# A change to a kernel

A Trainium2 kernel in Tile. Each change is traced through the code before it is run; then its result is given, and at the end why.

## The inputs

From the reference program:

~~~python
D_MODEL = 1024
BATCH = 1
SEQ = 512
DEPTH = 2
CHUNK = 64
Q_BLOCK = 128
MLA_HEADS = 8
Q_LORA = 384
KV_LORA = 256
QK_NOPE = 64
QK_ROPE = 32
V_HEAD = 64
ROPE_THETA = 10000.0
MLSTM_HEADS = 8
MLSTM_HEAD_DIM = 64
MLSTM_W = MLSTM_HEADS * MLSTM_HEAD_DIM
MLSTM_CONV = 4
D_FF = 2816
FFN_CONV = 3
MLA_W = MLA_HEADS * V_HEAD
IN_SIZES = (Q_LORA, KV_LORA, QK_ROPE,
            MLSTM_W, MLSTM_W, MLSTM_W, MLSTM_W,
            MLSTM_HEADS, MLSTM_HEADS,
            D_MODEL, D_MODEL)
IN_COLS = sum(IN_SIZES)
CTX_LEN = 256
GRID_W = 64
N_MIXERS = 2
N_HEADS = 16
N_KV_HEADS = 4
HEAD_DIM = D_MODEL // N_HEADS
KV_GROUP = N_HEADS // N_KV_HEADS
ROPE_PAIRS_PER_AXIS = HEAD_DIM // 4
CONV_WIDTH = 31
CONV_PAD = CONV_WIDTH // 2
D_FF_2 = (((8 * D_MODEL + 2) // 3 + 255) // 256) * 256
N_CONV_LAYERS = (DEPTH + N_MIXERS - 1) // N_MIXERS
N_ATTN_LAYERS = DEPTH // N_MIXERS
N_MOD = 6
EPS = 1e-6
_drawn_inputs = setup_inputs
def setup_inputs(seed=0):
    out = dict(first_inputs(seed))
    for name, value in second_inputs(seed + 1).items():
        if name != "x":
            out[name + "_2"] = value
    return out
def setup_inputs(seed=0):
    import zlib
    import numpy as np
    out = dict(_drawn_inputs(seed))
    spreads = {}
    factors = {'norm_mix_w': 8.0,
     'q_norm_w': 8.0,
     'kv_norm_w': 8.0,
     'mlstm_conv_b': 43.517,
     'mlstm_head_norm_w': 8.0,
     'norm_ffn_w': 5.924,
     'ffn_conv_b': 6.013,
     'final_norm_w': 2.758,
     'conv_b_pw1_2': 27.241,
     'conv_b_dw_2': 8.0,
     'conv_ln_g_2': 13.242,
     'conv_ln_b_2': 64.0,
     'conv_b_pw2_2': 54.486,
     'attn_q_g_2': 8.0,
     'attn_k_g_2': 8.0,
     'b_mod_2': 3.123}
    for name, (base, spread) in spreads.items():
        noise = np.random.default_rng([zlib.crc32(name.encode()), seed]).standard_normal(out[name].shape)
        drawn = base * np.exp(spread * noise) if base else spread * noise
        out[name] = __import__('jax').numpy.asarray(drawn.astype(out[name].dtype))
    for name, factor in factors.items():
        out[name] = (out[name] * factor).astype(out[name].dtype)
    return out
~~~

## The kernel

This version passes the check below. Parts that the changes do not touch are left out, as marked.

~~~python
from contextlib import ExitStack
import numpy as np
import concourse.bass as bass
import concourse.tile as tile
from concourse import mybir
F32 = mybir.dt.float32
F32R = mybir.dt.float32r
I32 = mybir.dt.int32
AF = mybir.ActivationFunctionType
ALU = mybir.AluOpType
AX = mybir.AxisListType
PSUM = bass.MemoryType.PSUM
DRAM = bass.MemoryType.DRAM
D = 1024
T = 512
TC = 256
KD = 8
FF = 2816
EPS = 1e-6
NEG = -1e30
_CONST = {}
def _constants():
    parts = []
    def put(name, a):
        a = np.asarray(a, np.float32)
        assert a.shape[0] == 128
        a = a.reshape(128, -1)
        o = sum(p.shape[1] for p in parts)
        _CONST[name] = (o, a.shape[1])
        parts.append(a)
# ... lines 31 to 46 left out
CONSTS = _constants()
class Stream:
    def __init__(self, n, c):
        self.n = n
        self.c = c
        self.x = None
        self.xd = None
        self.halves = [slice(i, i + 256) for i in range(0, n, 256)]
class Squares:
    def __init__(self, net, st, pe=False):
        self.net = net
        self.st = st
        self.pe = pe
        self.begun = set()
        self.count = {}
        self.psum = {}
        self.done = {}
        self.acc = None if pe else net.st(st, "acc", "acc")
    def ones(self, pt, src, n, first, last):
        g = n // 128
        m = 128 // g
        for i in range(g):
            self.net.nc.tensor.matmul(
                pt[m * i:m * i + m], lhsT=self.net.ones[:, :m], rhs=src[:, i * 128:(i + 1) * 128], start=first, stop=last,
            )
    def add(self, sl, src, square=True):
        nc = self.net.nc
        w = sl.stop - sl.start
        if self.pe:
            c = self.count.get(sl.start, 0)
            if c == 0:
                self.psum[sl.start] = self.net.ps(128, "nrm", "nm")
            sq = src
            if square:
# ... lines 81 to 93 left out
    def total(self, sl):
        if self.pe:
            return self.psum[sl.start]
        blocks = range(sl.start, sl.stop, 128)
        pt = self.net.ps(2 * len(blocks), "nrm", "nm")
        for i, b in enumerate(blocks):
            self.net.nc.tensor.matmul(
                pt[:, 2 * i:2 * i + 2], lhsT=self.acc[:, b:b + 128], rhs=self.net.ones[:, 0:2], start=True, stop=True,
            )
        return pt
class Net:
    HP = 300
    def __init__(self, tc, a, out, stop=None):
        self.tc = tc
        self.nc = tc.nc
        self.a = a
        self.out = out
        self.stop = stop
        self.fillers = []
        self.npsum = 0
        self.dual = False
    def pool(self, stack, name, reuse="tile", **kw):
        return stack.enter_context(self.tc.tile_pool(name=name, bufs=1, reuse_waits=reuse, **kw))
    def open_tags(self, pool, tags):
        self.tag_pool.update({t: (pool, b) for t, b in tags.items()})
    def t(self, tag, name, shape=(128, 512), dt=F32):
        pool, bufs = self.tag_pool[tag]
        return pool.tile(list(shape), dt, name=name, tag=tag, bufs=bufs)
    def st(self, st, tag, name, dt=F32):
        return self.t(tag + st.c, name, (128, st.n), dt)
    def psum(self, **tags):
        self.pstack.close()
        self.npsum += 1
        self.pbufs = tags
        self.pp = self.pool(self.pstack, f"ps{self.npsum}", space=PSUM)
    def ps(self, n=512, name="pt", tag="pt"):
        return self.pp.tile([128, n], F32, name=name, tag=tag, bufs=self.pbufs[tag])
    def tiny(self, shape, name, bufs=6, dt=F32):
        return self.tp.tile(list(shape), dt, name=name, tag=name, bufs=bufs)
    def split(self, src, hi, lo):
        nc = self.nc
        nc.scalar.copy(hi, src)
        nc.vector.tensor_tensor(lo, src, hi.bitcast(F32), ALU.subtract)
    def spill(self, t, name):
        d = self.dp.tile(list(t.shape), F32, name=name)
        self.nc.sync.dma_start(out=d, in_=t)
        return d
    def reload(self, d, t):
        self.nc.sync.dma_start(out=t, in_=d)
        return t
    def load_x(self, st, k, sl, tag):
        t = self.t(tag, "xr", (128, sl.stop - sl.start))
        self.nc.sync.dma_start(out=t, in_=st.xd[k][:, sl])
        return t
    def spill_x(self, st, name):
        st.xd = [self.spill(t, f"{name}_{k}") for k, t in enumerate(st.x)]
    def wraw(self, src, k0, nk, c0, n, hp=None):
        t = self.wp.tile([128, nk, n], F32, name="wraw", tag="raw", bufs=self.nraw)
        with self.tc.high_priority(offset=self.HP if hp is None else hp):
            self.nc.sync.dma_start(
                out=t, in_=src[k0 * 128:(k0 + nk) * 128, c0:c0 + n].rearrange("(k p) n -> p k n", p=128)
            )
        return t
    def wsplit(self, raw, nk, n):
        hi = self.wp.tile([128, nk, n], F32R, name="whi", tag="whi", bufs=self.nw)
        lo = self.wp.tile([128, nk, n], F32R, name="wlo", tag="wlo", bufs=self.nw)
        with self.tc.high_priority(offset=self.HP):
            self.split(raw, hi, lo)
        return hi, lo
    def mm3(self, out, quads, first=True, last=True):
        n = len(quads)
        for i, (sh, sl, mh, ml) in enumerate(quads):
            for j, (x, y) in enumerate(((sh, mh), (sh, ml), (sl, mh))):
                self.nc.tensor.matmul(
                    out, lhsT=x, rhs=y,
                    start=first and i == 0 and j == 0, stop=last and i == n - 1 and j == 2,
                )
    def cols(self, src, k0, nk, c0, ncols, key=lambda m: m, raws=()):
        units = []
        for i, c in enumerate(range(0, ncols, 256)):
            w = min(256, ncols - c)
            box = list(raws[i:i + 1])
            def raw(c=c, w=w, box=box):
                if not box:
                    box.append(self.wraw(src, k0, nk, c0 + c, w))
                return box[0]
            for j in range(0, w, 128):
                units.append((
                    key((c + j) // 128),
                    lambda raw=raw, j=j: self.wsplit(raw()[:, :, j:j + 128], nk, 128),
                ))
        return units
    def mm(self, unit, act, sl, out, m=128):
        hi, lo = unit
        self.mm3(out, [(hi[:, k, :m], lo[:, k, :m], h[:, sl], l[:, sl]) for k, (h, l) in enumerate(zip(*act))])
    def outs(self, count, acts):
        res = [[] for _ in range(count)]
        for t, act in enumerate(acts):
            n = act[0][0].shape[-1]
            for j in range(count):
                if t == 0:
                    res[j].append(self.ps(n))
                else:
                    if j % 2 == 0:
                        pair = self.ps(n * min(2, count - j), "pq", "pq")
                    res[j].append(pair[:, n * (j % 2):n * (j % 2) + n])
        return res
# ... lines 201 to 211 left out
                        pt = self.ps(sl.stop - sl.start, "pt")
# ... lines 213 to 230 left out
    def fill(self, n=1):
        while n and self.fillers:
            try:
                next(self.fillers[0])
                n -= 1
            except StopIteration:
                self.fillers.pop(0)
    def finish(self, gen):
        while any(g is gen for g in self.fillers):
            self.fill()
    def setup(self, stack):
        nc, a = self.nc, self.a
        self.kp = self.pool(stack, "const")
        self.tp = self.pool(stack, "tiny")
        self.wp = self.pool(stack, "w")
        self.dp = self.pool(stack, "dram", reuse="pool", space=DRAM)
        self.gstack = stack.enter_context(ExitStack())
        self.gpool = self.pool(self.gstack, "psg", space=PSUM)
        self.pstack = stack.enter_context(ExitStack())
        self.psum(pt=6, nm=1)
        self.tag_pool = {}
        self.nraw = 2
        self.nw = 4
        cst = self.kp.tile([128, CONSTS.shape[1]], F32, name="cst")
        nc.sync.dma_start(out=cst, in_=a["consts"])
        self.k = {n: cst[:, o:o + w] for n, (o, w) in _CONST.items()}
        self.ident = self.k["ident"]
        self.ones = self.kp.tile([128, 128], F32, name="ones")
        nc.vector.memset(self.ones, 1.0)
        self.eps = self.kp.tile([128, 1], F32, name="eps")
        nc.vector.memset(self.eps, EPS)
    def vectors(self):
        nc, a = self.nc, self.a
        rows = []
        v1 = lambda ap: ap.rearrange("(r p) -> r p", p=128)
        def add(name, ap, n):
            rows.append((name, ap, n))
        add("c", a["c"].rearrange("b (r p) -> (b r) p", p=128), 8)
        add("c2", a["c_2"].rearrange("b (r p) -> (b r) p", p=128), 8)
        add("cc2", v1(a["c_ctx_2"]), 8)
        for l in range(2):
            add(f"ada_b{l}", v1(a["ada_b"][l]), 48)
            add(f"nmix{l}", v1(a["norm_mix_w"][l]), 8)
            add(f"qn{l}", v1(a["q_norm_w"][l]), 3)
            add(f"kvn{l}", v1(a["kv_norm_w"][l]), 2)
            add(f"mcw{l}", a["mlstm_conv_w"][l].rearrange("j (r p) -> (j r) p", p=128), 32)
            add(f"mcb{l}", v1(a["mlstm_conv_b"][l]), 8)
            add(f"hn{l}", v1(a["mlstm_head_norm_w"][l]), 4)
            add(f"nffn{l}", v1(a["norm_ffn_w"][l]), 8)
            add(f"fcw{l}", a["ffn_conv_w"][l].rearrange("j (r p) -> (j r) p", p=128), 132)
            add(f"fcb{l}", v1(a["ffn_conv_b"][l]), 44)
        add("fin", v1(a["final_norm_w"]), 8)
        for l in range(2):
            add(f"b_mod{l}", v1(a["b_mod_2"][l]), 48)
            add(f"ng{l}", a["norm_g_2"][l].rearrange("j (r p) -> (j r) p", p=128), 32)
        add("bpw1", v1(a["conv_b_pw1_2"][0]), 16)
        add("bdw", v1(a["conv_b_dw_2"][0]), 8)
        add("dww", a["conv_w_dw_2"][0].rearrange("j (r p) -> (j r) p", p=128), 248)
        add("lng", v1(a["conv_ln_g_2"][0]), 8)
        add("lnb", v1(a["conv_ln_b_2"][0]), 8)
        add("bpw2", v1(a["conv_b_pw2_2"][0]), 8)
        total = sum(n for _, _, n in rows)
        ng = -(-total // 128)
        vec = self.kp.tile([128, ng * 128], F32, name="vec")
        self.v = {}
        o = 0
        pieces = [[] for _ in range(ng)]
        for name, ap, n in rows:
            self.v[name] = vec[:, o:o + n]
            done = 0
            while done < n:
                g, r = divmod(o + done, 128)
                step = min(n - done, 128 - r)
                pieces[g].append((r, step, ap[done:done + step]))
                done += step
            o += n
        def load(g, tag=None):
            if tag:
                stage = self.t(tag, "vstage", (128, 128))
            else:
                stage = self.tp.tile([128, 128], F32, name="vstage", tag="scr", bufs=2)
            used = 0
            for r, step, ap in pieces[g]:
                nc.scalar.dma_start(out=stage[r:r + step], in_=ap)
                used = r + step
            pt = self.ps(128, "vt", "nm")
            nc.tensor.transpose(pt[:, :used], stage[:used], self.ident[:used, :used])
            nc.vector.tensor_copy(vec[:, g * 128:g * 128 + used], pt[:, :used])
        def rest(tag):
            for g in range(1, ng):
                load(g, tag)
                yield
        load(0)
        return rest
    def load_tokens(self, src, st, tag, acc, stage=None):
        nc = self.nc
        st.x = [self.st(st, tag, f"x{k}") for k in range(KD)]
        for tb in range(st.n // 128):
            if stage:
                t = self.t(stage, "xin", (128, D))
            else:
                t = self.wp.tile([128, D], F32, name="xin", tag="raw", bufs=self.nraw)
            nc.sync.dma_start(out=t, in_=src[tb * 128:(tb + 1) * 128, :])
            for q in range(2):
                pt = self.ps(512, "xt")
                for j in range(4):
                    nc.tensor.transpose(pt[:, j * 128:(j + 1) * 128], t[:, (q * 4 + j) * 128:(q * 4 + j + 1) * 128], self.ident)
                for j in range(4):
                    dst = st.x[q * 4 + j][:, tb * 128:(tb + 1) * 128]
                    if j % 2:
                        nc.scalar.copy(dst, pt[:, j * 128:(j + 1) * 128])
                    else:
                        nc.vector.tensor_copy(dst, pt[:, j * 128:(j + 1) * 128])
            if tb % 2:
                sl = slice(tb * 128 - 128, tb * 128 + 128)
                for k in range(KD):
                    acc.add(sl, st.x[k][:, sl])
                acc.done[sl.start] = self.rstd(acc, sl, D)
    def silu_cols(self, names):
        nc = self.nc
        t = self.kp.tile([128, KD, 32], F32, name="cs")
        nc.vector.memset(t, 0.0)
        for i, n in enumerate(names):
            nc.scalar.activation(t[:, :, i], self.v[n], AF.Silu)
        return t
    def gemv(self, src, bias, outs, sections, tag="gv"):
        nc = self.nc
        for s in sections:
            pt = self.gpool.tile([128, 256], F32, name="gv", tag="gv", bufs=1)
            for k in range(KD):
                for i in range(2):
                    w = self.t(tag + "w", "gvw")
                    c = s * 1024 + i * 512
                    nc.sync.dma_start(out=w, in_=src[k * 128:(k + 1) * 128, c:c + 512])
                    for j in range(2):
                        b = 64 * i + 32 * j
                        nc.tensor.matmul(
                            pt[b:b + 32], lhsT=self.cs[:, k], rhs=w[:, j * 256:(j + 1) * 256], start=k == 0, stop=k == KD - 1,
                        )
                yield
            e = self.t("s", "gve", (128, 256))
            nc.scalar.copy(e, pt)
            tr = self.gpool.tile([128, 256], F32, name="gt", tag="gv", bufs=1)
            for c in range(2):
                nc.tensor.transpose(tr[:, c * 128:(c + 1) * 128], e[:, c * 128:(c + 1) * 128], self.ident)
            trv = tr.rearrange("p (c j r) -> p j c r", c=2, j=4)
            for i, o in outs.items():
                nc.vector.tensor_tensor(
                    o[s].rearrange("p (j c) -> p j c", j=4), trv[:, :, :, i],
                    bias[:, s * 8:(s + 1) * 8].rearrange("p (j c) -> p j c", j=4), ALU.add,
                )
    def gemv1(self, src, bias, out, sections, tag="gv", width=512):
        nc = self.nc
        g = width // 128
        for s in sections:
            for c0 in range(0, 1024, width):
                acc = self.t(tag + "a", "gva", (128, width))
                for k in range(KD):
                    w = self.t(tag + "w", "gvw", (128, width))
                    c = s * 1024 + c0
                    nc.sync.dma_start(out=w, in_=src[k * 128:(k + 1) * 128, c:c + width])
                    if k == 0:
                        nc.vector.tensor_scalar(acc, w, self.cs[:, 0, 0:1], None, ALU.mult)
                    else:
                        nc.vector.scalar_tensor_tensor(acc, w, self.cs[:, k, 0:1], acc, ALU.mult, ALU.add)
                    if k % 2 or width == 1024:
                        yield
                if width == 1024:
                    pt = self.ps(2 * g, "gv")
                else:
                    pt = self.gpool.tile([128, 2 * g], F32, name="gv", tag="gv", bufs=1)
                for j in range(g):
                    nc.tensor.matmul(
                        pt[:, 2 * j:2 * j + 2], lhsT=acc[:, j * 128:(j + 1) * 128], rhs=self.ones[:, 0:2], start=True, stop=True,
                    )
                m = slice(c0 // 128, c0 // 128 + g)
                nc.vector.tensor_tensor(
                    out[s][:, m], pt.rearrange("p (j t) -> p j t", t=2)[:, :, 0], bias[:, s * 8:(s + 1) * 8][:, m], ALU.add,
                )
    def mod_tiles(self, name):
        return [self.kp.tile([128, 8], F32, name=f"{name}{s}") for s in range(6)]
    def start_gemv(self, g):
        self.fillers.append(g)
        return g
    def scale_cols(self, sc, w, name):
        t = self.tiny([128, KD], name, bufs=2)
        self.nc.vector.scalar_tensor_tensor(t, sc, 1.0, w, ALU.add, ALU.mult)
        return t
    def rstd(self, acc, sl, width):
        nc = self.nc
        if sl.start in acc.done:
            return acc.done[sl.start]
        pt = acc.total(sl)
        w = pt.shape[-1]
        r = self.tiny([128, 128], "rsm", bufs=2)[:, :w]
        nc.scalar.activation(r, pt, AF.Sqrt, bias=self.eps, scale=1.0 / width)
        nc.vector.reciprocal(r, r)
        return self.spread(acc.st, r, slice(0, sl.stop - sl.start), sl.stop - sl.start)
    def spread(self, st, r, sl, total):
        n = sl.stop - sl.start
        pb = self.ps(n, "nrb", "nm")
        rows = r.shape[-1] == 128
        m = 128 * 128 // total
        for i in range(n // 128):
            b = i + sl.start // 128
            if rows:
                lhsT, rhs = self.ident[:, m * b:m * b + 1].to_broadcast([128, 128]), r
            else:
                lhsT, rhs = r[:, 2 * b:2 * b + 1].to_broadcast([128, 128]), self.ident
            self.nc.tensor.matmul(pb[:, i * 128:(i + 1) * 128], lhsT=lhsT, rhs=rhs, start=True, stop=True)
        rb = self.t("s" + st.c, "rb", (128, n))
        self.nc.scalar.copy(rb, pb)
        return rb
    def new_h(self, st, tag="h"):
        h = [self.st(st, tag, "h", F32R) for _ in range(2 * KD)]
        return h[0::2], h[1::2]
    def norm_part(self, st, h, acc, sl, a, b):
        nc = self.nc
        r = self.rstd(acc, sl, D)
        w = sl.stop - sl.start
        for k in range(KD):
            u = self.t("s" + st.c, "u", (128, w))
            hi, lo = h[0][k][:, sl], h[1][k][:, sl]
            nc.vector.scalar_tensor_tensor(u, st.x[k][:, sl], a[:, k:k + 1], r, ALU.mult, ALU.mult)
            nc.scalar.activation(hi, u, AF.Identity, bias=b[:, k:k + 1])
            nc.vector.scalar_tensor_tensor(lo, u, b[:, k:k + 1], hi.bitcast(F32), ALU.add, ALU.subtract)
    def norm(self, st, acc, a, b):
        h, step = self.normer(st, a, b)
        for sl in st.halves:
            step(sl, acc)
        return h
    def normer(self, st, a, b):
        h = []
        def step(sl, acc):
            if not h:
                h.extend(self.new_h(st))
            self.norm_part(st, h, acc, sl, a, b)
        return h, step
    def attn_out(self, yp, sums, tag="y"):
        nc = self.nc
        inv = self.tiny([128, 2, 4], "sinv", bufs=2)
        nc.vector.reciprocal(inv, sums)
        rb = self.ps(512, "rb", "b")
        for b in range(4):
            for e in range(2):
                nc.tensor.matmul(
                    rb[64 * e:64 * e + 64, b * 128:(b + 1) * 128], lhsT=inv[:, e, b:b + 1].to_broadcast([128, 64]),
                    rhs=self.ident, start=True, stop=True,
                )
        y = self.t("yt", "y")
        nc.scalar.copy(y, rb)
        nc.vector.tensor_tensor(y, yp, y, ALU.mult)
        hi = self.t(tag, "yh", dt=F32R)
        lo = self.t(tag, "yl", dt=F32R)
        self.split(y, hi, lo)
        return hi, lo
class First(Net):
    def run(self, st, late):
        nc, a = self.nc, self.a
        rstack, gstack, mstack = ExitStack(), ExitStack(), ExitStack()
        self.open_tags(self.pool(rstack, "xf", side="right"), dict(x=8, f=8))
        self.open_tags(self.pool(gstack, "gv", side="right"), dict(gva=1, gvw=3))
        sstack = ExitStack()
        self.open_tags(self.pool(sstack, "first", side="right"), dict(gsa=2, gsw=9))
        acc = Squares(self, st, pe=True)
        self.load_tokens(a["x"][0], st, "x", acc, "gsw")
        self.cs = self.silu_cols(["c", "c2", "cc2"])
        mods = [self.mod_tiles(f"mod{l}") for l in range(2)]
        ada = (lambda sec: self.gemv(a["ada_w"][0], self.v["ada_b0"], {0: mods[0]}, sec),
               lambda sec: self.gemv1(a["ada_w"][1], self.v["ada_b1"], mods[1], sec))
        raws = []
        for k, _ in enumerate(zip(
            self.gemv1(a["ada_w"][0], self.v["ada_b0"], mods[0], (1,), "gs", 1024),
            self.gemv(a["ada_w"][0], self.v["ada_b0"], {0: mods[0]}, (0,), "gs"),
            strict=True,
        )):
            if k in (4, 5):
                raws.append(self.wraw(a["w_in"][0], 0, KD, 256 * len(raws), 256, 0))
        sstack.close()
        self.fillers.append(late("p"))
        self.open_tags(self.pool(mstack, "mix", side="right"), dict(yt=1, g=2, qT=4, p=3, kv8=2, kT=4))
        self.pos_tables()
        gen = [self.start_gemv(ada[0]((2, 3, 4, 5))), self.start_gemv(ada[1](range(6)))]
        self.second_gemv()
        self.kT = [[self.t("kT", f"kT{i}{j}", (96, 512), F32R) for j in range(2)] for i in range(2)]
        mix = lambda l: (self.scale_cols(mods[l][1], self.v[f"nmix{l}"], "acol"), mods[l][0])
        ffn = lambda l: (self.scale_cols(mods[l][4], self.v[f"nffn{l}"], "acol"), mods[l][3])
        h = self.norm(st, acc, *mix(0))
        if self.stop == "norm":
            st.x = [t.bitcast(F32) for t in h[0]]
        for l in range(2):
            if self.stop != "norm":
                h = self.mixer(l, st, h, mods[l][2], gen[l], lambda: self.normer(st, *ffn(l)), () if l else raws)
            if self.stop in ("norm", f"mixer{l}"):
                mstack.close()
                gstack.close()
                return rstack
            if l:
                mstack.close()
            else:
                self.finish(gen[1])
            nxt, step = self.final_normer(st) if l else self.normer(st, *mix(1))
            self.ffn(l, st, h, mods[l][5], step, self.open_ctx if l else None)
            h = nxt
            if self.stop == f"ffn{l}":
                if l == 0:
                    mstack.close()
                gstack.close()
                return rstack
        gstack.close()
        self.spill_x(st, "x1")
        self.h0 = h
        return rstack
    def final_normer(self, st):
        nc = self.nc
        cols = self.mod_cols(0, 0, 0)
        sq = Squares(self, st, pe=True)
        h, step = self.normer(st, *cols)
        def final(sl, acc):
            r = self.rstd(acc, sl, D)
            for k in range(KD):
                x = st.x[k][:, sl]
                nc.vector.scalar_tensor_tensor(x, x, self.v["fin"][:, k:k + 1], r, ALU.mult, ALU.mult)
                sq.add(sl, x)
            step(sl, sq)
        return h, final
    def start2(self, st, late):
        rstack, gstack = ExitStack(), ExitStack()
        self.open_tags(self.pool(rstack, "xf", side="right"), dict(x=8, f=8))
        self.open_tags(self.pool(gstack, "gv", side="right"), dict(gvw=3))
        for _ in late("s"):
            pass
        self.cs = self.silu_cols(["c", "c2", "cc2"])
        self.second_gemv()
        acc = Squares(self, st)
        self.load_tokens(self.a["x"][0], st, "x", acc)
        self.wide_psum()
        self.open_ctx()
        gstack.close()
        self.h0 = self.norm(st, acc, *self.mod_cols(0, 0, 0))
        self.spill_x(st, "x1")
        return rstack
    def wide_psum(self):
        for g in self.gen2:
            self.finish(g)
        self.pstack.close()
        self.gstack.close()
        self.psum(pt=4, pq=2, nm=2)
    def second_gemv(self):
        a = self.a
        self.mods2 = [[self.mod_tiles(f"m2{l}x"), self.mod_tiles(f"m2{l}c")] for l in range(2)]
        self.gen2 = [self.start_gemv(self.gemv(a["w_mod_2"][l], self.v[f"b_mod{l}"], {1: self.mods2[l][0], 2: self.mods2[l][1]}, range(6)))
                     for l in range(2)]
    def mod_cols(self, l, j, t):
        m = self.mods2[l][t]
        i = 0 if j == 0 else 3
        return self.scale_cols(m[i + 1], self.norm_g(l, 2 * j), f"acol{t}"), m[i]
    def norm_g(self, l, j):
        return self.v[f"ng{l}"][:, 8 * j:8 * j + 8]
    def pos_tables(self):
        nc, a = self.nc, self.a
        pi = self.kp.tile([128, 4], I32, name="posi")
        nc.scalar.dma_start(out=pi, in_=a["positions"].rearrange("o (b p) -> p (o b)", p=128))
        pf = self.kp.tile([128, 4], F32, name="posf")
        nc.vector.tensor_copy(pf, pi)
        ang = self.kp.tile([128, 4, 16], F32, name="ang")
        n = self.kp.tile([128, 4, 16], F32, name="angn")
        for b in range(4):
            nc.vector.tensor_scalar(ang[:, b], self.k["inv"], pf[:, b:b + 1], None, ALU.mult)
        magic = float(1.5 * 2 ** 23)
        tp = 2 * np.pi
        c1 = 6.28125
        c2 = float(np.round((tp - c1) * 2 ** 20) / 2 ** 20)
        c3 = float(np.float32(tp - c1 - c2))
        nc.vector.tensor_scalar(n, ang, float(1 / tp), magic, ALU.mult, ALU.add)
        nc.vector.tensor_scalar(n, n, magic, None, ALU.subtract)
        for c in (c1, c2, c3):
            nc.vector.scalar_tensor_tensor(ang, n, -c, ang, ALU.mult, ALU.add)
        self.sin = self.kp.tile([128, 4, 16], F32, name="sin")
        self.cos = self.kp.tile([128, 4, 16], F32, name="cos")
        nc.scalar.activation(self.sin, ang, AF.Sin)
        nc.scalar.activation(self.cos, ang, AF.Sin, scale=0.5)
        nc.vector.tensor_tensor(self.cos, self.cos, self.cos, ALU.mult)
        nc.vector.tensor_scalar(self.cos, self.cos, -2.0, 1.0, ALU.mult, ALU.add)
    def rope(self, x, heads, tb=None):
        nc = self.nc
        bs = slice(0, 4) if tb is None else slice(tb, tb + 1)
        nb = bs.stop - bs.start
        x1, x2 = x[:, :, :, 0:16], x[:, :, :, 16:32]
        shp = [128, nb, heads, 16]
        cos = self.cos[:, bs, None, :].to_broadcast(shp)
        sin = self.sin[:, bs, None, :].to_broadcast(shp)
        t = self.tiny([128, 4] + shp[1:], "scr", bufs=2)
        nc.vector.tensor_tensor(t[:, 0], x1, cos, ALU.mult)
        nc.gpsimd.tensor_tensor(t[:, 1], x2, sin, ALU.mult)
        nc.vector.tensor_tensor(t[:, 2], x2, cos, ALU.mult)
        nc.gpsimd.tensor_tensor(t[:, 3], x1, sin, ALU.mult)
        nc.vector.tensor_tensor(x1, t[:, 0], t[:, 1], ALU.subtract)
        nc.vector.tensor_tensor(x2, t[:, 2], t[:, 3], ALU.add)
    def mixer(self, l, st, h, gate, gen, nxt, raws):
        nc, a = self.nc, self.a
        hh, hl = h
        w_in = a["w_in"][l]
        acts = [h]
        self.spill_x(st, f"xd{l}")
        parts = [(0, sl) for sl in st.halves]
        cq, ckv, acc = [], [], {}
        def ev_c(lst, nm, wname, tag):
            def f(m, t, sl, pt):
                sq = self.t("s", "sq")
                nc.scalar.activation(sq, pt, AF.Square)
                if m:
                    nc.vector.tensor_tensor(sq, sq, acc[nm], ALU.add)
                acc[nm] = sq
                w = self.v[f"{wname}{l}"][:, m:m + 1]
                hi = self.t(tag, nm + "h", dt=F32R)
                lo = self.t(tag, nm + "l", dt=F32R)
                nc.scalar.activation(hi, pt, AF.Copy, scale=w)
                nc.vector.scalar_tensor_tensor(lo, pt, w, hi.bitcast(F32), ALU.mult, ALU.subtract)
                lst.append((hi, lo))
            return f
        rst = {}
        def rms_tok(nm, width, scale):
            pt = self.ps(8, "st", "nm")
            for tb in range(4):
                nc.tensor.matmul(
                    pt[:, 2 * tb:2 * tb + 2], lhsT=acc[nm][:, tb * 128:(tb + 1) * 128], rhs=self.ones[:, 0:2],
                    start=True, stop=True,
                )
            r = self.tiny([128, 8], "r" + nm, bufs=2)
            nc.scalar.activation(r, pt, AF.Sqrt, bias=self.eps, scale=1.0 / width)
            nc.vector.reciprocal(r, r)
            if scale is not None:
                nc.vector.tensor_scalar(r, r, scale, None, ALU.mult)
            rst[nm] = r
        ev_q, ev_k = ev_c(cq, "cq", "qn", "f"), ev_c(ckv, "ck", "kvn", "y")
        self.gemm(
            self.cols(w_in, 0, KD, 0, 640, raws=raws), acts,
            lambda m, *r: ev_q(m, *r) if m < 3 else ev_k(m - 3, *r), parts, lead=4,
        )
        rms_tok("cq", 384, float(96 ** -0.5))
        rms_tok("ck", 256, None)
        raw = self.wp.tile([128, KD, 96], F32, name="wmisc", tag="raw", bufs=self.nraw)
        with self.tc.high_priority(offset=self.HP):
            for o, c0 in ((0, 640), (32, 2720), (64, 2728)):
                nc.sync.dma_start(out=raw[:, :, o:o + 32], in_=w_in[:, c0:c0 + 32].rearrange("(k p) n -> p k n", p=128))
        unit = self.wsplit(raw, KD, 96)
        misc = self.ps()
        self.mm(unit, h, slice(0, T), misc[:96], m=96)
        krt = self.t("p", "krt", (32, 512))
        nc.scalar.copy(krt, misc[0:32])
        gb = self.tiny([8, 2], "gateb", bufs=2)
        nc.scalar.dma_start(out=gb, in_=a["mlstm_gate_b"][l].rearrange("(g h) -> h g", g=2))
        gates = []
        for i in range(2):
            r = self.t("s", "grow", (8, 512))
            nc.scalar.activation(r, misc[32 + 32 * i:40 + 32 * i], AF.Identity, bias=gb[:, i:i + 1])
            gates.append(self.spill(r, f"grow{l}{i}"))
        pt = self.ps(128, "krp", "nm")
        for tb in range(4):
            nc.tensor.transpose(pt[:, tb * 32:(tb + 1) * 32], krt[:, tb * 128:(tb + 1) * 128], self.ident[:32, :32])
        krk = self.t("p", "krk", (128, 4, 1, 32))
        nc.scalar.copy(krk.rearrange("p b o r -> p (b o r)"), pt)
        self.rope(krk, 1)
        pt = self.ps(512, "krp", "nm")
        for tb in range(4):
            nc.tensor.transpose(pt[:32, tb * 128:(tb + 1) * 128], krk[:, tb, 0, :], self.ident)
        krs = self.t("p", "krs", (96, 512))
        nc.scalar.copy(krs[64:96], pt[:32])
        for i in range(2):
            kh, kl = self.kT[i]
            nc.scalar.copy(kh[64:96], krs[64:96])
            nc.vector.tensor_tensor(kl[64:96], krs[64:96], kh[64:96].bitcast(F32), ALU.subtract)
        qt, kvt = [], []
        w_uq, w_ukv = a["w_uq"][l], a["w_ukv"][l]
        for g in range(2):
            raw = self.wraw(w_uq, 0, 3, g * 384, 384)
            u0 = self.wsplit(raw[:, 0:2], 2, 384)
# ... lines 709 to 731 left out
        self.psum(pt=2, a=2, b=2, c=1)
        ym = self.mla(qt, kvt)
        pm, gm, gl = [], [], []
        def ev_spill(lst, nm, func):
            def f(m, _, sl, pt):
                t = self.t("g", nm)
                nc.scalar.activation(t, pt, func)
                lst.append(self.spill(t, f"{nm}{l}_{m}"))
            return f
        def br(wsrc, ys, evac, **kw):
            self.gemm(self.cols(wsrc, 0, len(ys), 0, D), [([y[0] for y in ys], [y[1] for y in ys])], evac, **kw)
        def proj(c0, n, evac):
            self.gemm(self.cols(w_in, 0, KD, c0, n), acts, evac)
        proj(2736, D, ev_spill(gm, "gm", AF.Sigmoid))
        qk = []
        def ev_qk(m, t, sl, pt):
            w = lambda j: self.v[f"mcw{l}"][:, 8 * j + m:8 * j + m + 1]
            o = self.t("x", "qk")
            nc.scalar.activation(o, pt, AF.Identity, scale=w(3), bias=self.v[f"mcb{l}"][:, m:m + 1])
            for j in (2, 1, 0):
                d = 3 - j
                nc.vector.scalar_tensor_tensor(o[:, d:], pt[:, :T - d], w(j), o[:, d:], ALU.mult, ALU.add)
            nc.scalar.activation(o, o, AF.Silu)
            qk.append(o)
# ... lines 756 to 782 left out
        else:
            self.psum(pt=6, nm=1)
            self.finish(gen)
        hn, step = nxt()
        mg = []
        mlo = [self.t("kv8", "mlo", (128, 4, 512), F32R) for _ in range(2)]
        def ev_bl(m, t, sl, pt):
            g1 = self.reload(gm[m], self.t("qT", "rg"))
            p1 = self.reload(pm[m], self.t("qT", "rp"))
            g2 = self.reload(gl[m], self.t("qT", "rl"))
            nc.gpsimd.tensor_tensor(g1, g1, p1, ALU.mult)
            nc.vector.tensor_tensor(g2, pt, g2, ALU.mult)
            nc.vector.tensor_tensor(g2, g2, g1, ALU.add)
            hi = self.t("f", "mh", dt=F32R)
            lo = mlo[m // 4][:, m % 4]
            self.split(g2, hi, lo)
            mg.append((hi, lo))
        br(a["w_br_mlstm"][l], yl, ev_bl)
        st.x = [self.reload(d, self.t("x", "x")) for d in st.xd]
        acc = Squares(self, st)
        def ev_x(m, t, sl, pt):
            x = st.x[m][:, sl]
            nc.vector.scalar_tensor_tensor(x, pt, gate[:, m:m + 1], x, ALU.mult, ALU.add)
            acc.add(sl, x)
        br(a["w_out"][l], mg, ev_x, parts=parts, tail=4, done=lambda t, sl: step(sl, acc))
        return hn
    def mla(self, qt, kvt):
# ... lines 810 to 856 left out
        def values(j, pr, pts, yp):
            kv, hg = kvt[j // 2], 2 * (j % 2)
            c0, nkb = pr * 256, 2 * pr + 2
            for kb in range(nkb):
                f = 0 if kb < nkb - 1 else 128
                for e in range(2):
                    v0 = (hg + e) * 128 + 64
                    nc.tensor.matmul(
                        yp[64 * e:64 * e + 64, c0 + f:c0 + 256], lhsT=kv[:, kb, v0:v0 + 64],
                        rhs=pts[e][kb // 2][:, kb % 2, f:256],
                        start=kb == 0, stop=kb == nkb - 1, skip_group_check=True,
                    )
# ... lines 869 to 878 left out
                def ready(j=j, pr=pr, pts=pts, sums=sums):
                    if pr == 0:
                        self.yp = self.ps(512, "yp", "c")
                    values(j, pr, pts, self.yp)
                    if pr:
                        out.append(self.attn_out(self.yp, sums))
        ready()
        return out
    def mlstm(self, l, gates, qk, vx, so):
# ... lines 888 to 896 left out
        bb = self.t("qT", "bb", (8, 4, 128))
        ch = lambda t, c: t.rearrange("p (c n) -> p c n", c=4)[:, c]
        one = self.ones[:8, :]
        for c in range(4):
# ... lines 901 to 924 left out
        pt = self.ps(64, "gw", "b")
# ... lines 926 to 930 left out
        dr = self.dp.tile([3, 8, 512], F32, name=f"rows{l}")
        dd = self.dp.tile([8, 4], F32, name=f"decd{l}")
# ... lines 933 to 1020 left out
        return out
    def ffn(self, l, st, h, gate, step, between=None):
        nc, a = self.nc, self.a
        up, down = a["ffn_w_up"][l], a["ffn_w_down"][l]
        xs = st.x
        parts = [(0, sl) for sl in st.halves]
        acc = None
        for g0, gn in ((0, 6), (6, 8), (14, 8)):
            acts, held = [], {}
            def conv(m, pt, name):
                w = lambda j: self.v[f"fcw{l}"][:, 44 * j + m:44 * j + m + 1]
                o = self.t("s", name)
                nc.scalar.activation(o, pt, AF.Identity, scale=w(2), bias=self.v[f"fcb{l}"][:, m:m + 1])
                for j in (1, 0):
                    d = 2 - j
                    nc.vector.scalar_tensor_tensor(o[:, d:], pt[:, :T - d], w(j), o[:, d:], ALU.mult, ALU.add)
                return o
            def ev_up(key, t, sl, pt):
                kind, m = key
                if kind == "a":
                    g = held[m] = conv(m, pt, "ga")
                    nc.scalar.activation(g, g, AF.Gelu_apprx_tanh)
                    return
                v = conv(22 + m, pt, "va")
                g = held.pop(m)
                nc.vector.tensor_tensor(g, g, v, ALU.mult)
                hi = self.t("f", "fh", dt=F32R)
                lo = self.t("y", "fl", dt=F32R)
                self.split(g, hi, lo)
                acts.append((hi, lo))
            ua = self.cols(up, 0, KD, g0 * 128, gn * 128, lambda m: ("a", g0 + m))
            uv = self.cols(up, 0, KD, FF + g0 * 128, gn * 128, lambda m: ("v", g0 + m))
            units = [u for pair in zip(ua, uv) for u in pair]
            self.gemm(units, [h], ev_up, parts, lead=0 if g0 else 4)
            last = g0 + gn == 22
            if between and g0 == 6:
                between()
            if last:
                acc = Squares(self, st)
            def ev_down(m, t, sl, pt):
                x = xs[m][:, sl]
                nc.vector.scalar_tensor_tensor(x, pt, gate[:, m:m + 1], x, ALU.mult, ALU.add)
                if last:
                    acc.add(sl, x)
            self.gemm(
                self.cols(down, g0, gn, 0, D), [([t[0] for t in acts], [t[1] for t in acts])], ev_down, parts,
                tail=4 if last else 0, done=lambda t, sl: step(sl, acc),
            )
class Second(First):
    GROUPS = ((8, 8, 8, 4, 4, 4, 4, 4), (5, 5, 5, 5, 5, 5, 6, 8))
    def open_ctx(self):
        self.cstack = ExitStack()
        self.open_tags(self.pool(self.cstack, "c"), dict(hc=16, yc=8, sc=4, accc=1, xrc=4))
        self.ctx = Stream(TC, "c")
        acc = Squares(self, self.ctx)
        self.load_tokens(self.a["ctx_2"][0], self.ctx, "y", acc)
        self.hc0 = self.norm(self.ctx, acc, *self.mod_cols(0, 0, 1))
        self.spill_x(self.ctx, "cx")
        self.conv_weights()
    def run2(self, st, rstack):
        ctx = self.ctx
        streams = [st, ctx]
        wide = [(0, sl) for sl in st.halves]
        col = lambda l, i, t, j: self.post_col(self.mods2[l][t][i], self.norm_g(l, j), t)
        yc = self.conv_in(ctx, self.hc0, self.GROUPS[0])
        hc = self.layer_norm(ctx, *yc, self.new_h(ctx))
# ... lines 1087 to 1092 left out
        self.layer_norm(st, *yx, (hx[0::2], hx[1::2]))
        hc_, step = self.poster(ctx, col(0, 2, 1, 1), self.mod_cols(0, 1, 1), "xr")
        self.conv_out(ctx, hc, None, step)
        self.spill_x(ctx, "x01c")
        hx_, step = self.poster(st, col(0, 2, 0, 1), self.mod_cols(0, 1, 0), "xr")
        ys = self.conv_out(st, (hx[0::2], hx[1::2]), wide, step)
        hstack.close()
        if self.stop == "conv":
# ... lines 1101 to 1103 left out
        self.spill_x(st, "x01")
        nxt = [self.poster(s, col(0, 5, t, 3), self.mod_cols(1, 0, t), "xr") for t, s in enumerate(streams)]
        self.swiglu(0, streams, [hx_, hc_], [(1, slice(0, TC))] + wide, [n[1] for n in nxt], "a")
        self.spill_x(st, "x02")
        xstack.close()
# ... lines 1109 to 1111 left out
        at = Attention(self, st)
        nx = self.poster(st, col(1, 2, 0, 1), self.mod_cols(1, 1, 0), "xr", "h2")
        at.run([n[0] for n in nxt], self.cstack)
        xstack = ExitStack()
        self.open_tags(self.pool(xstack, "end", side="right"), dict(xr=6, h2=16))
# ... lines 1117 to 1121 left out
        end = col(1, 5, 0, 3)
        def finish(ys, sl, acc):
            self.residual(st, ys, acc, end, sl, "xr")
            if not self.stop:
                self.store(ys, sl)
        st.x = self.swiglu(1, [st], [nx[0]], wide, [finish], "h")[0]
        return xstack
    def post_col(self, gate, g, t):
        c = self.tiny([128, KD], f"pcol{t}", bufs=2)
        self.nc.vector.tensor_tensor(c, gate, g, ALU.mult)
        return c
    def residual(self, st, ys, acc, col, sl, tag, acc2=None):
        nc = self.nc
        r = self.rstd(acc, sl, D)
        for k in range(KD):
            xr = self.load_x(st, k, sl, tag)
            y = ys[k][:, sl]
            nc.vector.scalar_tensor_tensor(y, y, col[:, k:k + 1], r, ALU.mult, ALU.mult)
            nc.vector.tensor_tensor(y, y, xr, ALU.add)
            if acc2:
                acc2.add(sl, y)
    def poster(self, st, col, mod, tag, htag="h"):
        h = []
        sq = []
        def step(ys, sl, acc):
            if not h:
                h.extend(self.new_h(st, htag))
                sq.append(Squares(self, st, pe=True))
                st.x = ys
            if self.stop in ("conv", "attn"):
                return
            self.residual(st, ys, acc, col, sl, tag + st.c, sq[0])
            self.norm_part(st, h, sq[0], sl, *mod)
        return h, step
    def conv_weights(self):
        nc = self.nc
        wdw = self.a["conv_w_dw_2"][0]
        self.wt = self.kp.tile([128, 32, 8], F32, name="wt")
        pt = self.ps(256, "wtp", "nm")
        for q in range(8):
            wre = self.t("s", "wre", (8, 4, 4, 32))
# ... lines 1163 to 1171 left out
    def conv_in(self, s, h, groups):
# ... lines 1173 to 1179 left out
        tile_ = lambda shape, nm, bufs: cp.tile(shape, F32, name=nm, tag=nm, bufs=bufs)
        dr = self.dp.tile([KD, 128, n + 32], F32, name=f"ud{s.c}")
        ys, held = [], {}
        sums = Squares(self, s, pe=True)
        def taps(i, u):
# ... lines 1185 to 1209 left out
            else:
                w = lambda t: self.v["dww"][:, 8 * t + i:8 * t + i + 1]
                nc.scalar.activation(y, u[:, 4 * g_:4 * g_ + n], AF.Identity, scale=w(4 * g_), bias=bias)
                for t in range(4 * g_ + 1, 31):
# ... lines 1214 to 1217 left out
        def ev(key, t, sl, pt):
# ... lines 1219 to 1230 left out
            taps(i, u)
        ua = self.cols(w1, 0, KD, 0, D, lambda m: ("a", m))
        ug = self.cols(w1, 0, KD, D, D, lambda m: ("g", m))
        self.gemm([u for pair in zip(ua, ug) for u in pair], [h], ev, group=2)
        stack.close()
        return ys, sums
    def layer_norm(self, s, ys, sums, h):
# ... lines 1238 to 1241 left out
        for sl in s.halves:
# ... lines 1243 to 1253 left out
        return h
    def conv_out(self, s, h, parts, step):
        ys = [None] * KD
        acc = Squares(self, s)
        def ev(m, t, sl, pt):
            if ys[m] is None:
                ys[m] = self.st(s, "y", "y2")
            y = ys[m][:, sl]
            self.nc.scalar.activation(y, pt, AF.Identity, bias=self.v["bpw2"][:, m:m + 1])
            acc.add(sl, y)
        self.gemm(
            self.cols(self.a["conv_w_pw2_2"][0], 0, KD, 0, D), [h], ev, parts, tail=4 if parts else 0,
            done=lambda t, sl: step(ys, sl, acc),
        )
        if not parts:
            step(ys, slice(0, s.n), acc)
        return ys
    def swiglu(self, l, streams, hs, parts, steps, tag):
# ... lines 1272 to 1280 left out
        for g0, gn in ((0, 4), (4, 6), (10, 6), (16, 6)):
            acts = [([], []) for _ in streams]
            held = {}
            def ev_up(key, t, sl, pt):
# ... lines 1285 to 1296 left out
                acts[t][1].append(lo)
            ua = self.cols(w1, 0, KD, g0 * 128, gn * 128, lambda m: ("a", m))
            uv = self.cols(w3, 0, KD, g0 * 128, gn * 128, lambda m: ("v", m))
            self.gemm([u for pair in zip(ua, uv) for u in pair], hs, ev_up, parts, lead=4 if first else 0, group=2)
            last = g0 + gn == 22
            if last:
                accs = [Squares(self, s) for s in streams]
            def ev_down(m, t, sl, pt):
                if first:
                    ys[t][m] = self.st(streams[t], "y", "fy")
                    nc.scalar.copy(ys[t][m], pt)
                    return
                y = ys[t][m][:, sl]
                nc.vector.tensor_tensor(y, y, pt, ALU.add)
                if last:
                    accs[t].add(sl, y)
            self.gemm(
                self.cols(w2, g0, gn, 0, D), acts, ev_down, parts, tail=4 if last else 0,
                done=lambda t, sl: steps[t](ys[t], sl, accs[t]),
            )
            first = False
# ... lines 1318 to 1332 left out
class Attention:
    def __init__(self, net, st):
        self.n = net
        self.st = st
        nc, a, kp = net.nc, net.a, net.kp
        self.gq = kp.tile([128, 2, 64], F32, name="gqk")
        for i, nm in enumerate(("attn_q_g_2", "attn_k_g_2")):
            nc.sync.dma_start(out=self.gq[:, i], in_=a[nm].to_broadcast([128, 64]))
        self.ktok = [None] * 6
        self.vtok = [None] * 6
    def tables(self):
# ... lines 1344 to 1348 left out
        for i in range(2):
            g = self.gq[:, i].rearrange("p (i e) -> p e i", e=2)
            row = []
            for e, tr, nm in ((0, cos, "c0"), (1, sin, "s1"), (0, sin, "s0"), (1, cos, "c1")):
                t = net.t("tab", f"{nm}{i}", (128, 4, 32))
                nc.gpsimd.tensor_tensor(t, tr, g[:, e, None, :].to_broadcast([128, 4, 32]), ALU.mult)
                row.append(t)
# ... lines 1356 to 1369 left out
    def head_rstd(self, pt, heads, r, scale=None):
        n = self.n
        nc = n.nc
        sq = n.t("s", "hsq", (128, heads * 64))
        nc.scalar.activation(sq, pt, AF.Square)
        nc.vector.tensor_reduce(r, sq.rearrange("p (h e) -> p h e", h=heads), AX.X, ALU.add)
        nc.scalar.activation(r, r, AF.Sqrt, bias=n.eps, scale=1.0 / 64)
        nc.vector.reciprocal(r, r)
        if scale is not None:
            nc.vector.tensor_scalar(r, r, scale, None, ALU.mult)
# ... lines 1380 to 1424 left out
    def run(self, hs, cstack):
# ... lines 1426 to 1456 left out
        def prep(j, kk):
            kv = j // 2
            if j % 2 == 0:
                kk = [n.t("kk", nm, (128, 768), F32R) for nm in ("kkh", "kkl")]
                for o, w in ((0, 4), (4, 2)):
                    pt = n.ps(w * 128, "kp", "b")
# ... lines 1463 to 1505 left out
        def values(j, pr, pts, yp):
            kv = j // 2
            for kb in range(6):
                for e in range(2):
                    nc.tensor.matmul(yp[64 * e:64 * e + 64, pr * 256:pr * 256 + 256], lhsT=self.vtok[kb][:, kv * 64:kv * 64 + 64],
                                     rhs=pts[e][:, kb], start=kb == 0, stop=kb == 5)
# ... lines 1512 to 1523 left out
                def ready(j=j, pr=pr, pts=pts, sums=sums):
                    if pr == 0:
                        self.yp = n.ps(512, "yp", "c")
                    values(j, pr, pts, self.yp)
                    if pr:
                        ys.append(n.attn_out(self.yp, sums, "h"))
        ready()
        n.psum(pt=6, nm=2)
        self.ys = ys
        stack.close()
    def out(self, parts, step):
        n = self.n
        nc, ys = n.nc, self.ys
        out = [None] * KD
        acc = Squares(n, self.st)
        def ev(m, t, sl, pt):
            if out[m] is None:
                out[m] = n.t("y", "y2")
            y = out[m][:, sl]
            nc.scalar.copy(y, pt)
            acc.add(sl, y)
        n.gemm(
            n.cols(n.a["attn_wo_2"][0], 0, KD, 0, D), [([y[0] for y in ys], [y[1] for y in ys])], ev, parts, tail=4,
            done=lambda t, sl: step(out, sl, acc),
        )
        return out
# ... lines 1550 to 1566 left out
_INS = [
# ... lines 1568 to 1574 left out
def kernel(**inputs):
# ... lines 1576 to 1581 left out
    for n, v in given.items():
        arrays[f"in_{n}_dram"] = v
        aps[n] = nc.dram_tensor(f"in_{n}_dram", v.shape, mybir.dt.from_np(v.dtype), kind="ExternalInput").ap()
    out = nc.dram_tensor("out_0_dram", (1, T, D), F32, kind="ExternalOutput").ap()
# ... lines 1586 to 1590 left out
~~~

## The check

Each version is built for the chip and then run in the instruction-level simulator with its race detector on. The run must end, and the outputs must be finite and agree with the reference within bounds. A version can fail by a data race, a semaphore race, a deadlock, NaN or inf, wrong values, a read of memory that it has not written, or a refusal by the build. The simulator fills memory that was never written with NaN and refuses most reads of bytes that still belong to an earlier tile. Tile gives a tile its slot at its first write; tiles of one tag take their slots in the order in which the code first writes them, while other ready work may be reordered; a deadlock over slots is found when the kernel is built.

## Change 1, to the kernel above

~~~diff
--- before.py
+++ after.py
@@ -395,10 +395,7 @@
                         nc.vector.scalar_tensor_tensor(acc, w, self.cs[:, k, 0:1], acc, ALU.mult, ALU.add)
                     if k % 2 or width == 1024:
                         yield
-                if width == 1024:
-                    pt = self.ps(2 * g, "gv")
-                else:
-                    pt = self.gpool.tile([128, 2 * g], F32, name="gv", tag="gv", bufs=1)
+                pt = self.ps(2 * g, "gvt", "nm")
                 for j in range(g):
                     nc.tensor.matmul(
                         pt[:, 2 * j:2 * j + 2], lhsT=acc[:, j * 128:(j + 1) * 128], rhs=self.ones[:, 0:2], start=True, stop=True,
@@ -455,16 +452,18 @@
             nc.scalar.activation(hi, u, AF.Identity, bias=b[:, k:k + 1])
             nc.vector.scalar_tensor_tensor(lo, u, b[:, k:k + 1], hi.bitcast(F32), ALU.add, ALU.subtract)
     def norm(self, st, acc, a, b):
-        h, step = self.normer(st, a, b)
+        h, step = self.normer(st, lambda: (a, b))
         for sl in st.halves:
             step(sl, acc)
         return h
-    def normer(self, st, a, b):
+    def normer(self, st, cols):
         h = []
+        ab = []
         def step(sl, acc):
             if not h:
                 h.extend(self.new_h(st))
-            self.norm_part(st, h, acc, sl, a, b)
+                ab.extend(cols())
+            self.norm_part(st, h, acc, sl, *ab)
         return h, step
     def attn_out(self, yp, sums, tag="y"):
         nc = self.nc
@@ -510,7 +509,7 @@
         self.fillers.append(late("p"))
         self.open_tags(self.pool(mstack, "mix", side="right"), dict(yt=1, g=2, qT=4, p=3, kv8=2, kT=4))
         self.pos_tables()
-        gen = [self.start_gemv(ada[0]((2, 3, 4, 5))), self.start_gemv(ada[1](range(6)))]
+        gen = [self.start_gemv(ada[0]((2, 3, 4, 5))), ada[1](range(6))]
         self.second_gemv()
         self.kT = [[self.t("kT", f"kT{i}{j}", (96, 512), F32R) for j in range(2)] for i in range(2)]
         mix = lambda l: (self.scale_cols(mods[l][1], self.v[f"nmix{l}"], "acol"), mods[l][0])
@@ -520,7 +519,7 @@
             st.x = [t.bitcast(F32) for t in h[0]]
         for l in range(2):
             if self.stop != "norm":
-                h = self.mixer(l, st, h, mods[l][2], gen[l], lambda: self.normer(st, *ffn(l)), () if l else raws)
+                h = self.mixer(l, st, h, mods[l][2], gen[l], lambda: self.normer(st, lambda: ffn(l)), () if l else raws)
             if self.stop in ("norm", f"mixer{l}"):
                 mstack.close()
                 gstack.close()
@@ -528,8 +527,8 @@
             if l:
                 mstack.close()
             else:
-                self.finish(gen[1])
-            nxt, step = self.final_normer(st) if l else self.normer(st, *mix(1))
+                self.fillers.insert(0, gen[1])
+            nxt, step = self.final_normer(st) if l else self.normer(st, lambda: self.finish(gen[1]) or mix(1))
             self.ffn(l, st, h, mods[l][5], step, self.open_ctx if l else None)
             h = nxt
             if self.stop == f"ffn{l}":
@@ -545,7 +544,7 @@
         nc = self.nc
         cols = self.mod_cols(0, 0, 0)
         sq = Squares(self, st, pe=True)
-        h, step = self.normer(st, *cols)
+        h, step = self.normer(st, lambda: cols)
         def final(sl, acc):
             r = self.rstd(acc, sl, D)
             for k in range(KD):
~~~

### Trace

1. Hunks in order.
 - `gemv1`: the small PSUM result now comes from `self.ps(2 * g, "gvt", "nm")` at every width. Before, it was tag `pt` at width 1024 and `gpool` tag `gv` at width 512.
 - `norm`/`normer`: the columns come from a callable, evaluated once in the first `step` into `ab`.
 - `run`: `ada[1](range(6))` is created but not appended to `fillers`.
 - `run`: the mixer's `nxt` wraps `ffn(l)` in a lambda.
 - `run`: after mixer 0, `self.finish(gen[1])` becomes `self.fillers.insert(0, gen[1])`. `mix(1)` becomes `lambda: self.finish(gen[1]) or mix(1)`.
 - `final_normer`: `lambda: cols`.

2. Does tag `nm` exist whenever `gemv1` reaches the new line? There are two uses. The first is the `zip` at the start, under `self.psum(pt=6, nm=1)` from `setup`: section (1,), width 1024, g=8, a [128,16] tile. The second is gen[1], width 512, g=4, a [128,8] tile. The mixer opens `self.psum(pt=2, a=2, b=2, c=1)`, which has no `nm`, so a `gemv1` tail there would raise a KeyError. gen[1] is not in `fillers` during mixer 0, however, because it is inserted only after `self.mixer(0, ...)` returns. By then the `else` branch has run `self.psum(pt=6, nm=1)`. The `if` condition is left out, but it pairs with `self.finish(gen)`. The `else` branch must be layer 0's, since gen[0] supplies the layer 0 gate and `wide_psum` belongs where gen2 is drained.

3. Can gen[1] survive into mixer 1, where `nm` vanishes? In `ffn(0)` the last group (14, 8) calls `done=lambda t, sl: step(sl, acc)`. The first `step` runs `ab.extend(cols())`, and so `self.finish(gen[1])`. `finish` loops until no filler is gen[1], and gen[1] sits at index 0, so each `fill()` advances it. It has 6 sections × 2 column blocks × 4 yields = 48 yields, then StopIteration pops it. Mixer 1's `finish(gen)` with gen[1] then finds nothing. The tag question closes on this call.

4. `finish` returns None, so `None or mix(1)` gives the tuple. `ab.extend` puts two tiles in, and `*ab` matches `a, b`. On the second half `h` is non-empty and `ab` is kept. `lambda: ffn(l)` closes over a loop variable, but it is called inside `mixer(l, ...)`, while l still has that value. `mix(1)` is a constant. `final_normer` passes the `cols` tuple. `norm` wraps `(a, b)`. All printed callers of `normer` are covered.

5. With `nm` at one slot, is it ever held open across a `gemv1` tail? The holders would be `Squares` with `pe=True`. In the first phase, `load_tokens` adds eight k for each 256-token slice and then calls `self.rstd(acc, sl, D)`. That reads the PSUM total and fills `acc.done`, and both slices are finished before the `zip` begins. `vectors.load` takes `vt`, transposes, copies and is done before its yield. In `ffn(0)` the accumulator is `Squares(self, st)` without pe. `total`, the Sqrt, and `spread`'s `nrb` are consecutive, with no `fill` between them. In `gemv1` itself, tile, matmuls and `tensor_tensor` have no yield between them. So each `nm` tile is written and read before the next one's first write.

6. Order inside the first step: `new_h` calls `tile()` only, then `finish` emits any `nm` tiles that gen[1] still has to ask for, then `norm_part` calls `rstd`, which takes `nm`. No nesting occurs. The gemm around it, whose body is left out, calls `self.ps(..., "pt")` in its printed line. Its open tail tiles in `pt` do not block `nm`.

7. Insertion ahead of a suspended generator. Old order: late, ada0, gen[1], gen2_0, gen2_1. Now fills during mixer 0 after ada0 reach gen2_0, a `gemv`. Its `pt` in `gpool` (tag `gv`, bufs=1) stays open over eight yields. Take a suspension at k=3 of a section: inserting gen[1] in front would, with the old width-512 allocation, request that one slot while its holder waits behind. That would be a cycle. The new line takes `nm` from `self.pp` instead, so the `gv` slot is untouched. gen2_0's accumulation is in its own bank, which no other tile's `start=True` clears. The PSUM page of the Trainium skill states that `first_mm` clears bits only in the bank it writes, over the quadrants written.

8. The shared SBUF tags under the same suspension: `gvw` has 3 slots. At a `gemv` yield both `w` tiles of that k have had their matmuls emitted, so they come free without gen2_0 resuming. `gva` has one slot and is used only by `gemv1`. Each `acc` is read by its four matmuls before the next one's first write. No slot of these tags is kept by the suspended gen2_0.

9. Who writes gen[1]'s inputs? `self.v["ada_b1"]` comes from `late("p")`. The rows total 1066, hence 9 groups, so `rest` has 8 yields. It is at the head of `fillers`, and `finish(gen[0])` cannot end before it is popped. Since `fill` always serves index 0, gen2_0 also starts only after late and ada0, so `b_mod0` and `b_mod1` are loaded. `self.cs` is written before either.

10. Who reads `mods[1]` early? `mods[l][2]` for l=1 is used in mixer 1's `ev_x`, and `ffn(1)` is evaluated in mixer 1. `mix(1)` reads sections 0 and 1 after `finish`. The old code finished before `normer` because it evaluated the columns eagerly, and the lambda carries that guard along. No read precedes its writer in code order, and Tile derives the semaphores from that order.

11. gen2 moves earlier, and `gemv` takes `self.t("s", "gve", ...)`. Could it meet a mixer point where all `s` slots are held? The `s` slot count, the fill sites inside gemm and the bodies of mla and mlstm are left out. It runs in mixer 0 and needs 8 + 32 filler steps before gen2 starts. `e` is written by the ScalarE copy and released by two transposes with no yield between, so it needs only a passing slot. A small risk remains on unseen lines, and no printed line realises it.

12. `acol` has two slots. Uses in order: mix(0), ffn(0), mix(1), ffn(1). The later `scale_cols` shortens the lifetimes. ffn(0)'s column was last read in mixer 0's steps, before mix(1) is written. `final_normer` uses `acol0`, a separate tag.

13. Banks: 6 + 1 for `pp` and 1 for `gpool` make 8, unchanged. The `nm` tiles pad to one bank. The matmul operands (F32 `acc` and `ones`) and the VectorE read of a single PSUM input are as before. `self.wide_psum` closes `gstack` only after finishing gen2, and gen[1] no longer uses that pool.

14. Weighing: no certain fault was found. The riskiest new access is gen[1]'s `nm` tile while gen2_0 is suspended. It is closed by `pt = self.ps(2 * g, "gvt", "nm")` together with the forced `self.finish(gen[1])` in ffn 0. What remains is a slot deadlock in `s` on unseen lines. The forecast is a pass.

Verdict before the run: it passes the check (chance of passing: 87 in 100).

### Result

The version passed the check.

## Why change 1 passed

A near version deadlocked:

~~~text
DeadlockException: Deadlock detected!
Tile gv_5505 (needed by I-5506, InstMatmult from kernel.py::403) is waiting for a slot of tag 'gv' (without tag= or offset=, a tile's tag is its name) of pool 'psg' (bufs=1); all of that tag's slots are held by gv_5191.
Tile gva_5511 (needed by I-5514, InstTensorScalarPtr from kernel.py::393) is waiting for a slot of tag 'gva' (without tag= or offset=, a tile's tag is its name) of pool 'gv' (bufs=1); all of that tag's slots are held by gva_5444.
[cut]
~~~

From that version to this one:

~~~diff
--- before.py
+++ after.py
@@ -396,8 +396,5 @@
                     if k % 2 or width == 1024:
                         yield
-                if width == 1024:
-                    pt = self.ps(2 * g, "gv")
-                else:
-                    pt = self.gpool.tile([128, 2 * g], F32, name="gv", tag="gv", bufs=1)
+                pt = self.ps(2 * g, "gvt", "nm")
                 for j in range(g):
                     nc.tensor.matmul(
~~~

The riskiest place is `self.fillers.insert(0, gen[1])`, which puts the `gemv1` generator ahead of fillers that may already be part-way through a section. The first of them after `late` and `ada[0]` is `gen2`, a `gemv`. It keeps its `gpool` tile `gv` (`bufs=1`) open over eight yields, and only its own later matmuls and the `nc.scalar.copy(e, pt)` after them let the slot go. `fill` serves only `self.fillers[0]`, so the holder cannot resume before `gen[1]` ends.

The near version still asked for `self.gpool.tile([128, 2 * g], F32, name="gv", tag="gv", bufs=1)`. Its message shows `gv_5505` waiting on `gv_5191` at a matmul. It also shows `gva_5511` waiting on `gva_5444`, likely because the blocked matmuls still had to read that sum. The message does not name the generator behind `gv_5191`; `gen2`'s first is likely.

The line `pt = self.ps(2 * g, "gvt", "nm")` takes the tile from the other PSUM pool, where no `nm` tile stays open across the insertion. The original order had `gen[1]` before `gen2`, so no `gemv` behind it had started. The deciding rule, one slot with its holder queued behind its waiter, and the holder's later `gvw` tiles behind the waiter's in their tag's order, comes from the code and the message.

On a chip. No chip run of this version is shown, and a pass in the simulator leaves that open.

The trace in hindsight. One remark is at odds with the rest: step 3 says that mixer 1's `finish(gen)` finds nothing, but the only printed `self.finish(gen)` is in the `else` branch that step 2 gives to layer 0. Nothing rests on it, since `gen[1]` is already drained in `ffn(0)`. Step 7 decided it: it named the suspended `gemv`, the single `gv` slot and the cycle that the old allocation would form. The near version's message shows the wait on that slot, though not which generator holds it. Steps 3, 5 and 6 close the new tag. The recounts hold: 48 yields, 1066 rows, 9 groups, 8 yields of `rest`, 32 yields of `ada[0]`, 8 banks.

Step 2 rested on inference, since the condition over the `else` is left out. Step 11 left open the `s` slots and the fill sites in unseen code. The pass settles both for this build.

To carry over. When a change moves a generator ahead of others that may be suspended, list the slots each suspended one holds across its yields, and check that the moved one asks for none of them and that its new tag exists and is free wherever it is drained.
